# A change to a kernel

A Trainium2 kernel in raw Bass. Each change is traced through the code before it is run; then its result is given, and at the end why.

## The inputs

From the reference program:

~~~python
D_MODEL = 1024
BATCH = 1
SEQ = 256
DEPTH = 1
N_META = 16
NORM_EPS = 1e-6
DA_HEADS = 8
DA_HEAD_DIM = 64
DA_V_DIM = 2 * DA_HEAD_DIM
DA_QK = DA_HEADS * 2 * DA_HEAD_DIM
DA_V = DA_HEADS * DA_V_DIM
Q_BLOCK = 128
ALIBI_SLOPES = tuple(2.0 ** (-8.0 * (h + 1) / DA_HEADS) for h in range(DA_HEADS))
DN_HEADS = 8
DN_HEAD_DIM = 128
DN_QK = DN_HEADS * DN_HEAD_DIM
DN_V = DN_HEADS * DN_HEAD_DIM
DN_CONV = 4
DN_CHUNK = 64
N_GROUPS = 4
EXPERTS_PER_GROUP = 8
N_EXPERTS = N_GROUPS * EXPERTS_PER_GROUP
D_EXPERT = 256
TOP_K = 2
IN_SIZES = (DA_QK, DA_QK, DA_V, DN_QK, DN_QK, DN_V, DN_V, DN_HEADS, DN_HEADS, D_MODEL, D_MODEL)
IN_OFFSETS = tuple(int(s) for s in np.cumsum(IN_SIZES)[:-1])
W_IN_COLS = int(sum(IN_SIZES))
kernel_name = "hybrid_diffattn_gdn_hmoe_block"
F32 = jnp.float32
~~~

The reference program's inputs, by name, type and shape:

~~~text
x: float32 [1, 256, 1024]
meta_tokens: float32 [16, 1024]
norm1_w: float32 [1, 1024]
w_in: float32 [1, 1024, 9232]
lambda_q1: float32 [1, 64]
lambda_k1: float32 [1, 64]
lambda_q2: float32 [1, 64]
lambda_k2: float32 [1, 64]
da_subln_w: float32 [1, 128]
dn_conv_w: float32 [1, 4, 3072]
dn_A_log: float32 [1, 8]
dn_dt_bias: float32 [1, 8]
dn_norm_w: float32 [1, 128]
w_branch_attn: float32 [1, 1024, 1024]
w_branch_dn: float32 [1, 1024, 1024]
w_out: float32 [1, 1024, 1024]
norm2_w: float32 [1, 1024]
router_group_w: float32 [1, 1024, 4]
router_group_b: float32 [1, 4]
router_expert_w: float32 [1, 1024, 32]
router_expert_b: float32 [1, 32]
expert_w_gate: float32 [1, 32, 1024, 256]
expert_w_up: float32 [1, 32, 1024, 256]
expert_w_down: float32 [1, 32, 256, 1024]
final_norm_w: float32 [1024]
~~~

## The kernel

This version passes the check below. Parts that the changes do not touch are left out, as marked.

~~~python
from contextlib import ExitStack
import math
import concourse.bass as bass
from concourse import mybir
P = 128
D = 1024
NC = D // P
META = 16
SEQ = 256
L = META + SEQ
TT = SEQ // P
H = 8
SCALE = 64 ** -0.5
LAMBDA_INIT = 0.8 - 0.6 * math.exp(-0.3 * 0)
EPS = 1e-6
NEG = -1e30
CONV = 4
N_GROUPS, PER_GROUP, N_EXPERTS, D_EXPERT = 4, 8, 32, 256
EPB = 4
N_BATCH = N_EXPERTS // EPB
CAP = P // EPB
UNIT = 2048
SLOTS = 12
NEXTRA = 4
NSS = 3 * H
F32 = mybir.dt.float32
F32R = mybir.dt.float32r
I32 = mybir.dt.int32
ALU = mybir.AluOpType
ACT = mybir.ActivationFunctionType
AX = mybir.AxisListType.X
W_COL = dict(aq=0, ak=1024, av=2048, dq=3072, dk=4096, dv=5120, gate=6144, ga=7184, gb=8208)
BA_COL = 7168
KINDS = ["ak", "av", "aq", "dq", "dk", "dv", "gate", "ga", "ya", "gb", "yd", "out"]
TILES = [(kind, j) for kind in KINDS for j in range(8)]
FIRST = {kind: 8 * i for i, kind in enumerate(KINDS)}
SPLIT = [n for n, (kind, _) in enumerate(TILES) if kind not in ("ya", "out")]
AHEAD = 3
NSPLIT = AHEAD + 2
TSLOTS = 6
N_UNITS = len(TILES) // 2
V_NORM1, V_SUBLN, V_DNW, V_NORM2, V_CONV = 0, 8, 9, 10, 18
N_VEC = V_CONV + CONV * 3 * H
def hybrid_block(nc, x, meta_tokens, norm1_w, w_in, lambda_q1, lambda_k1, lambda_q2, lambda_k2, da_subln_w,
                 dn_conv_w, dn_A_log, dn_dt_bias, dn_norm_w, w_branch_attn, w_branch_dn, w_out, norm2_w,
                 router_group_w, router_group_b, router_expert_w, router_expert_b, expert_w_gate,
                 expert_w_up, expert_w_down, final_norm_w, out, dbg=None):
    with ExitStack() as ctx:
        def sem(name):
            return ctx.enter_context(nc.semaphore(name))
        FLOATS = 53100
        base = -(-nc.sbuf_base // 64) * 64
        arena = nc.alloc_sbuf_tensor_at("arena", [P, FLOATS], F32, offset=base)
        bank = [ctx.enter_context(nc.psum_tensor(f"bank{i}", [P, 512], F32)) for i in range(8)]
        top = [0]
        def at(start, *shape):
            n = math.prod(shape)
            ap = arena[:, start:start + n]
            if len(shape) == 2:
                return ap.rearrange("p (a b) -> p a b", b=shape[1])
            if len(shape) == 3:
                return ap.rearrange("p (a b c) -> p a b c", b=shape[1], c=shape[2])
            return ap
        def rounded(name, start, a, b, kind=F32R):
            t = nc.alloc_sbuf_tensor_at(name, [P, a * b], kind, offset=base + 4 * start)
            return t[:, :].rearrange("p (a b) -> p a b", b=b)
        def new(*shape):
            start = top[0]
            top[0] += math.prod(shape)
            assert top[0] <= FLOATS, top[0]
            return at(start, *shape)
# ... lines 72 to 76 left out
        S = at(spare + 4 * SEQ, H, P)
# ... lines 78 to 90 left out
        NCOL = 2 * H + 1
        blog, alog, dtb, eA, beta, g, sp, tmp17 = (new(NCOL) for _ in range(8))
# ... lines 93 to 110 left out
        NPREP = 3
# ... lines 112 to 119 left out
        NACC = 3
# ... lines 121 to 129 left out
        NB = 8
# ... lines 131 to 143 left out
        junk = new(D)
        lgT = new(SEQ)
        ssq_part = new(TT, 4)
        lg, me, me2, eq, e1, e2 = new(TT, 36), new(TT, 32), new(TT, 32), new(TT, 32), new(TT, 32), new(TT, 32)
        cum, comb, asg, rank, ovf = new(TT, 32), new(TT, 32), new(TT, 32), new(TT, 32), new(TT, 32)
        gsel, gd, pen, pen_cum = new(TT, 4), new(TT, 4), new(TT, 4), new(TT, 4)
        sc = new(12, TT)
        pick, pickw = new(TT, EPB, CAP), new(TT, EPB, CAP)
        pickT = new(TT, P)
        xg = new(NC, P)
        sil, hid, hidT = new(D_EXPERT), new(D_EXPERT), new(2, P)
        dsb = new(D)
        ovcnt = new(2)
        ovi = new(1).bitcast(I32)
        ftmp = new(SEQ)
        fhT = new(2, SEQ)
        result = u2
        after_experts = -(-top[0] // 8) * 8
        extra = [at(yaT_start, UNIT)] + [at(after_experts + i * UNIT, UNIT) for i in range(NEXTRA - 1)]
        assert after_experts >= zone + 4096 and after_experts + 3 * UNIT <= FLOATS
        x_in, vec_in, wba_in, small_in = sem("x_in"), sem("vec_in"), sem("wba_in"), sem("small_in")
        h_in, norms_in, stored = sem("h_in"), sem("norms_in"), sem("stored")
        slot_in = [sem(f"slot_in{i}") for i in range(SLOTS)]
        extra_in = [sem(f"extra_in{i}") for i in range(NEXTRA)]
        ident_ready, const_ready = sem("ident_ready"), sem("const_ready")
        vec_T, vec_ready = sem("vec_T"), sem("vec_ready")
        ssq_ready, var_ready, rstd_ready, xn_ready = sem("ssq_ready"), sem("var_ready"), sem("rstd_ready"), sem("xn_ready")
        xT_ready, uT_ready = sem("xT_ready"), sem("uT_ready")
        ba_ready, ba_meta_ready, ba_spread, ba_logits = sem("ba_ready"), sem("ba_meta_ready"), sem("ba_spread"), sem("ba_logits")
        g_exp, g_ready, gc_ready, gc_copied, gate_cols = sem("g_exp"), sem("g_ready"), sem("gc_ready"), sem("gc_copied"), sem("gate_cols")
        cols_dve, lam_dot, lam_exp = sem("cols_dve"), sem("lam_dot"), sem("lam_exp")
        tile_ready, tile_copied, mixed = sem("tile_ready"), sem("tile_copied"), sem("mixed")
        tr_ready, tr_copied = sem("tr_ready"), sem("tr_copied")
        qz_ready, scores_ready, biased, nmax_ready, exp_ready, w_ready = (sem("qz_ready"), sem("scores_ready"), sem("biased"), sem("nmax_ready"), sem("exp_ready"), sem("w_ready"))
        o_ready, osq_ready, oss_ready = sem("o_ready"), sem("osq_ready"), sem("oss_ready")
        conv_ready, csig, silu_ready, csq_ready, css_ready, rs_ready, qk_ready, spread_ready, o_copied = (sem("conv_ready"), sem("csig"), sem("silu_ready"), sem("csq_ready"), sem("css_ready"), sem("rs_ready"), sem("qk_ready"), sem("spread_ready"), sem("o_copied"))
        gate_ready = sem("gate_ready")
        w_hi_ready, w_lo_dve, w_lo_pool, u_hi, u_lo = sem("w_hi_ready"), sem("w_lo_dve"), sem("w_lo_pool"), sem("u_hi"), sem("u_lo")
        yd_hi_ready, yd_lo_ready = sem("yd_hi_ready"), sem("yd_lo_ready")
        dn_pe = [sem("dn_pe_a"), sem("dn_pe_b")]
        dn_dve = [sem("dn_dve_a"), sem("dn_dve_b")]
        dn_act = [sem("dn_act_a"), sem("dn_act_b")]
        dn_pool = [sem("dn_pool_a"), sem("dn_pool_b")]
        dec_masked = [sem("dec_masked_a"), sem("dec_masked_b")]
        dve_step, act_step, pool_step = sem("dve_step"), sem("act_step"), sem("pool_step")
        ssq2_ready, var2_ready, rstd2_ready, u2_scaled, u2_ready, hT_ps, hT_ready = (
            sem(n) for n in ("ssq2_ready", "var2_ready", "rstd2_ready", "u2_scaled", "u2_ready", "hT_ps", "hT_ready"))
        lgT_ps, lgT_ready, f_u2T_ps, f_u2T = sem("lgT_ps"), sem("lgT_ready"), sem("f_u2T_ps"), sem("f_u2T")
        logits_ready, r_exp_in, r_exp, assigned, ranked, routed = (sem("logits_ready"), sem("r_exp_in"), sem("r_exp"), sem("assigned"), sem("ranked"), sem("routed"))
        rank_ready, ovf_ready, ov_sum, ov_flag = sem("rank_ready"), sem("ovf_ready"), sem("ov_sum"), sem("ov_flag")
# ... lines 194 to 196 left out
        slot_used, pick_made, hid_step, f_step = sem("slot_used"), sem("pick_made"), sem("hid_step"), sem("f_step")
# ... lines 198 to 202 left out
        w_gate_v = expert_w_gate[0].rearrange("e (c p) f -> c p e f", p=P)
        w_up_v = expert_w_up[0].rearrange("e (c p) f -> c p e f", p=P)
        w_down_v = expert_w_down[0].rearrange("e (c p) n -> c p e n", p=P)
# ... lines 206 to 209 left out
        def unit(u):
            return ring[:, u % TSLOTS, :].rearrange("p (c n) -> p c n", c=NC)
        def low_by_pool(q):
            return FIRST["dq"] <= q < FIRST["gate"] and q % 3 != 0
        def wait_split(eng, q):
            eng.wait_ge(w_hi_ready, q + 1)
            mine = [i for i in range(q + 1) if low_by_pool(i) == low_by_pool(q)]
            eng.wait_ge(w_lo_pool if low_by_pool(q) else w_lo_dve, len(mine))
        def split_source(eng, q):
            n = SPLIT[q]
            u, half = divmod(n, 2)
            eng.wait_ge(slot_in[u % TSLOTS], 16 * (u // TSLOTS + 1))
            if q >= NSPLIT:
                eng.wait_ge(tile_ready, SPLIT[q - NSPLIT] + 1)
            return unit(u)[:, :, half * P:(half + 1) * P]
        def split_high(q):
            nc.scalar.activation(w_hi[q % NSPLIT], split_source(nc.scalar, q), ACT.Copy).then_inc(w_hi_ready, 1)
        def split_low(eng, q):
            src = split_source(eng, q)
            eng.wait_ge(w_hi_ready, q + 1)
            eng.tensor_tensor(w_lo[q % NSPLIT], src, w_hi[q % NSPLIT].bitcast(F32), ALU.subtract).then_inc(
                w_lo_pool if low_by_pool(q) else w_lo_dve, 1)
        def splits_at(n):
            if n not in SPLIT:
                return []
            q = SPLIT.index(n)
            return [q + AHEAD] if q + AHEAD < len(SPLIT) else []
        def row(v, n):
            return v.rearrange("a n -> (a n)").unsqueeze(0).broadcast_to([P, n])
        def ring_gu(c, odd):
            return (extra[c] if odd and c < NEXTRA else ring[:, c, :]).rearrange("p (e m f) -> p e m f", e=EPB, m=2)
        def ring_down(half, fc):
            return ring[:, NC + 2 * half + fc, :].rearrange("p (e n) -> p e n", e=EPB)
        TOKENS = [slice(META + t * P, META + (t + 1) * P) for t in range(TT)] + [slice(0, META)]
        BY_DVE = ("ya", "yd", "out")
        def wait_tile_out(eng, n):
            kind = TILES[n][0]
            same = [i for i in range(n + 1) if (TILES[i][0] in BY_DVE) == (kind in BY_DVE)]
            eng.wait_ge(mixed if kind in BY_DVE else tile_copied, len(same))
        ATT_UNITS = H * TT
        SLOTS_A = 24 + 2
        SPREAD = [H + h for h in range(H)] + list(range(H)) + [2 * H + h for h in range(H)]
        N_DN = 2 * H
        def spread_bank(k):
            return bank[(2, 3, 5, 6)[k % 4] if k < N_DN else (5, 6)[k % 2]]
        def spread_at(m):
            return SPREAD[4 * (m - 22):min(4 * (m - 21), N_DN)] if m >= 22 else []
        def merge_rows(a, width):
            return a.unsqueeze(2).broadcast_to([P, a.shape[1], width])
        TR = []
        for h in range(H):
            TR.append(("v", h))
        for m in range(SLOTS_A):
            if 2 <= m < ATT_UNITS + 2:
                TR.append(("w", m - 2))
            if m >= 16 + 2 and m - 2 < 24:
                TR.append(("dv", m - 2 - 16))
        TR_NO = {k: i for i, k in enumerate(TR)}
        STEPS = ["s0", "s1", "s2", "s3", "s4", "s5", "s6", "s7", "x1", "t1", "x2", "t2", "x3", "t3", "w", "v", "o", "q"]
        META_STEPS = ["s0", "s1", "s2", "s3", "s4", "s5", "s6", "s7", "w", "m"]
        DN = [("meta", 0, s) for s in META_STEPS]
# ... lines 271 to 273 left out
        WORKS = {
# ... lines 275 to 279 left out
        def works(engine, key):
            t, _, s = key
            if t == "meta":
                if engine == "pool":
                    return s == "s2"
                if engine in ("dve", "act") and s == "w":
                    return engine == "dve"
            if engine == "dve" and s == "o":
                return t == 0
            return s in WORKS[engine]
        def done(engine, key, before=False):
            chain = [k for k in DN if k[1] == key[1]]
            upto = chain.index(key) + (0 if before else 1)
            return sum(works(engine, k) for k in chain[:upto])
        def wait_step(eng, engine, key, before=False):
            sems = {"pe": dn_pe, "dve": dn_dve, "act": dn_act, "pool": dn_pool}[engine]
            n = done(engine, key, before)
            if n:
                eng.wait_ge(sems[key[1]], n)
        every, first_half, rest = slice(None), slice(0, H // 2), slice(H // 2, H)
        RESULTS = [[(every, every, slice(0, SEQ - P)), (every, first_half, slice(SEQ - P, SEQ))],
                   [(every, rest, slice(SEQ - P, SEQ))]]
        AFTER = 4
        filler = list(range(FIRST["dq"] + SLOTS_A, FIRST["yd"] - AFTER))
        after = list(range(FIRST["yd"] - AFTER, FIRST["yd"]))
        MIX_ORDER = []
# ... lines 306 to 317 left out
        BEHIND = []
# ... lines 319 to 335 left out
        def _(sp):
# ... lines 337 to 339 left out
            for u in range(N_UNITS):
                kind, j = TILES[2 * u]
                if u >= TSLOTS:
# ... lines 343 to 346 left out
                    else:
                        sp.wait_ge(tile_ready, n + 2)
                src = branch_v[kind] if kind in branch_v else w_in_v
                c0 = (0 if kind in branch_v else W_COL[kind]) + j * P
                sp.dma_start(unit(u), src[:, :, c0:c0 + 2 * P]).then_inc(slot_in[u % TSLOTS], 16)
                if u == TSLOTS - 1:
                    for i, v in enumerate((lambda_q1, lambda_k1, lambda_q2, lambda_k2)):
                        sp.dma_start(lam_in[:, i, :], row(v, 64)).then_inc(small_in, 16)
                    for t in range(TT):
                        sp.dma_start(dtb[:, t * H:(t + 1) * H], row(dn_dt_bias, H)).then_inc(small_in, 16)
                        sp.dma_start(eA[:, t * H:(t + 1) * H], row(dn_A_log, H)).then_inc(small_in, 16)
                if u == N_UNITS - 2:
                    sp.wait_ge(tile_ready, FIRST["gb"] + 8)
                    for t in range(TT):
                        sp.dma_start(h_tok[:, t, :], x[0, t * P:(t + 1) * P, :]).then_inc(h_in, 16)
            def load_chunk(b, odd, s):
                signal = (extra_in if odd and s < NEXTRA else slot_in)[s]
                if s < NC:
                    sp.dma_start(ring_gu(s, odd)[:, :, 0, :], w_gate_v[s, :, bass.ds(b * EPB, EPB), :]).then_inc(signal, 16)
                    sp.dma_start(ring_gu(s, odd)[:, :, 1, :], w_up_v[s, :, bass.ds(b * EPB, EPB), :]).then_inc(signal, 16)
                else:
                    half, fc = divmod(s - NC, 2)
                    sp.dma_start(ring_down(half, fc), w_down_v[fc, :, bass.ds(b * EPB, EPB), half * 512:(half + 1) * 512]).then_inc(signal, 16)
            def wait_tiles(s):
                n = 2 * (N_UNITS - TSLOTS + s)
                if s >= TSLOTS:
                    sp.wait_ge(tile_ready, FIRST["out"])
                elif n in SPLIT:
                    wait_split(sp, SPLIT.index(n))
                    wait_split(sp, SPLIT.index(n + 1))
                else:
                    sp.wait_ge(tile_ready, n + 2)
            out_slots = [u % TSLOTS for u in range(FIRST["out"] // 2, N_UNITS)]
            for s in [s for s in range(SLOTS) if s not in out_slots] + out_slots:
                wait_tiles(s)
                load_chunk(0, False, s)
            for s in range(SLOTS):
                if s < NEXTRA:
                    sp.wait_ge(tile_ready, FIRST["out"] if s < 2 else len(TILES))
                else:
                    sp.wait_ge(slot_used, s + 1)
                load_chunk(1, True, s)
            with sp.Fori(0, N_BATCH // 2 - 1) as pair:
                for odd in (False, True):
                    for s in range(SLOTS):
                        sp.wait_ge(slot_used, (2 * pair + odd + (0 if s < NEXTRA else 1)) * SLOTS + s + 1)
                        load_chunk(2 * pair + 2 + odd, odd, s)
            sp.wait_ge(ov_flag, 1)
            beyond = sp.value_load(ovi[0:1, 0:1], min_val=0, max_val=2 * SEQ)
            with sp.If(beyond > 0):
                with sp.Fori(0, N_EXPERTS) as e:
                    sp.wait_ge(combined, N_BATCH)
                    sp.wait_ge(f_y, e * 4 + 1)
                    sp.dma_start(unit(0), w_gate_e[:, bass.ds(e, 1), :, :].rearrange("p a c f -> p (a c) f")).then_inc(f_in, 16)
                    sp.dma_start(unit(1), w_up_e[:, bass.ds(e, 1), :, :].rearrange("p a c f -> p (a c) f")).then_inc(f_in, 16)
                    sp.dma_start(f_down, w_down_e[:, bass.ds(e, 1), :, :].rearrange("p a c f -> p (a c) f")).then_inc(f_in, 16)
            for t in range(TT):
                sp.wait_ge(out_ready, t + 1)
                sp.dma_start(out[0, t * P:(t + 1) * P, :], result[:, t, :]).then_inc(stored, 16)
            sp.wait_ge(stored, 16 * TT)
        @block.gpsimd
        def _(pool):
            n_step = [0]
            def link(ins):
                n_step[0] += 1
                ins.then_inc(pool_step, 1)
                pool.wait_ge(pool_step, n_step[0])
            def select(o, i, pattern, op, fill, base, mult):
                return pool.affine_select(out=o, in_=i, pattern=pattern, compare_op=op, fill=fill,
                                          base=base, channel_multiplier=mult)
# ... lines 417 to 429 left out
            def blocks(dst, src, size, fill=0.0):
                v = dst.rearrange("p (b s) -> p b s", s=size)
                w = src.rearrange("p (b s) -> p b s", s=size)
                link(select(v, w, [[-size, P // size], [0, size]], ALU.is_ge, fill, 0, 1))
                link(select(v, v, [[size, P // size], [0, size]], ALU.is_ge, fill, size - 1, -1))
# ... lines 435 to 520 left out
            pool.wait_ge(rank_ready, 1)
            pool.tensor_scalar(eq, rank, float(CAP), None, ALU.is_ge).then_inc(routed, 1)
            pool.wait_ge(routed, 1)
            pool.tensor_tensor(ovf, eq, comb, ALU.mult).then_inc(ovf_ready, 1)
        @block.tensor
        def _(pe):
# ... lines 527 to 537 left out
            def ba_logit_products():
                pe.wait_ge(wba_in, 16)
                for t in range(3):
                    rows, c0 = (P, META + t * P) if t < TT else (META, 0)
                    for c in range(NC):
                        last = pe.matmul(bank[2][0:rows, 16 * t:16 * t + 16], uT[:, c, c0:c0 + rows], w_ba[:, c, :],
                                         start=(c == 0), stop=(c == NC - 1))
                last.then_inc(ba_ready, 1)
            def tile(n):
# ... lines 547 to 563 left out
                elif kind == "out":
                    t = j % 2
                    pe.wait_ge(mixed, 2 * NC)
                    for c in range(NC):
                        last = pe.matmul(ps[:, 0:SEQ], mixT[:, c, t * P:(t + 1) * P], unit(u)[:, c, :],
                                         start=(c == 0), stop=(c == NC - 1))
                else:
# ... lines 571 to 576 left out
                    for c in range(NC):
                        for i, (a, b) in enumerate(((hi, s_hi), (hi, s_lo), (lo, s_hi))):
                            last = pe.matmul(ps[:, 0:b.shape[2]], a[:, c, :], b[:, c, :],
                                             start=(c == 0 and i == 0), stop=(c == NC - 1 and i == 2))
                last.then_inc(tile_ready, 1)
            def tr_free(key):
                k = TR_NO[key]
                if k:
                    pe.wait_ge(tr_copied, k)
            def tr_values(h, key, src, with_meta):
                tr_free(key)
                if with_meta:
                    pe.transpose(bank[4][0:META, 0:P], src[:, 0:META], ident)
                for t in range(TT):
                    last = pe.transpose(bank[4][:, (t + 1) * P:(t + 2) * P], src[:, META + t * P:META + (t + 1) * P], ident)
                last.then_inc(tr_ready, 1)
            for n in range(FIRST["aq"]):
# ... lines 594 to 599 left out
                if n == 3:
                    pe.wait_ge(const_ready, 1)
                    pe.wait_ge(ba_meta_ready, 1)
                    pe.matmul(bank[3][:, 0:16], spread16[0:META, :], ba_meta[0:META, :], start=True, stop=True).then_inc(ba_spread, 1)
                if n >= FIRST["av"] + 1:
                    h = n - 1 - FIRST["av"]
                    wait_tile_out(pe, n - 1)
                    tr_values(h, ("v", h), vtmp[:, h % 2, :], True)
            for n in range(FIRST["aq"], FIRST["dq"]):
# ... lines 609 to 612 left out
                if n == FIRST["aq"] + 1:
# ... lines 614 to 617 left out
                    pe.matmul(bank[5][:, 17:33], ones, g[:, real], start=True, stop=True)
                    pe.matmul(bank[5][:, 33:34], block16, g[:, own], start=True, stop=True).then_inc(gc_ready, 1)
            def att_scores(i):
                h, t = divmod(i, TT)
                nk = META + (t + 1) * P
                pe.wait_ge(qz_ready, i + 1)
                if i:
                    pe.wait_ge(biased, i)
                for m in range(2):
                    last = pe.matmul(bank[2 + m][:, 0:nk], qz[:, i % NPREP, m, :], akT[:, h, 0:nk], start=True, stop=True)
                last.then_inc(scores_ready, 1)
            def att_turn(i):
                h, t = divmod(i, TT)
                pe.wait_ge(w_ready, i + 1)
                tr_free(("w", i))
                w = prob[:, i % 2, 0, :]
                pe.transpose(bank[4][0:META, 0:P], w[:, 0:META], ident)
                for k in range(t + 1):
                    last = pe.transpose(bank[4][:, (k + 1) * P:(k + 2) * P], w[:, META + k * P:META + (k + 1) * P], ident)
                last.then_inc(tr_ready, 1)
# ... lines 638 to 650 left out
            def row_sums(i, src, n):
                return pe.matmul(bank[7][0:NSS, 0:n], one_of[:, NSS - 1 - i:2 * NSS - 1 - i], src,
                                 start=(i == 0), stop=(i == NSS - 1))
            def att_ss(h):
                pe.wait_ge(osq_ready, h + 1)
                row_sums(2 * H + h, osq, SEQ).then_inc(oss_ready, 1)
            def conv_ss(c):
                pe.wait_ge(csq_ready, c + 1)
                row_sums(c, csq[:, c % 2, :], L).then_inc(css_ready, 1)
            def spread(k):
                if k == 0:
                    pe.wait_ge(rs_ready, 1)
                if k < 4:
                    pe.wait_ge(biased, ATT_UNITS)
                    pe.wait_ge(o_copied, H)
                    pe.wait_ge(osq_ready, H)
                else:
                    pe.wait_ge(qk_ready, k - 3 if k < N_DN else k - 1)
                pe.matmul(spread_bank(k)[:, 0:L], ident[:, SPREAD[k]:SPREAD[k] + 1].broadcast_to([P, P]), rs_rows,
                          start=True, stop=True).then_inc(spread_ready, 1)
            for m in range(SLOTS_A):
                tile(FIRST["dq"] + m)
# ... lines 673 to 688 left out
            def dn(t, c, s):
                w = work[c]
                X, Y, Z = (bank[2 + 3 * c + i][:, :].rearrange("p (h i) -> p h i", h=4) for i in range(3))
# ... lines 692 to 698 left out
                def each(o, lhsT, rhs, start=True, stop=True):
                    for h in range(n):
                        last = pe.matmul(o[:, h, :], lhsT(h), rhs(h), start=start, stop=stop)
                    return last
# ... lines 703 to 785 left out
            def piece_turn(i):
                pe.wait_ge(mixed, 16 + 2 * (i + 1))
                if i >= 2:
                    pe.wait_ge(hT_ready, i - 1)
                for k in range(2):
                    for t in range(TT):
                        last = pe.transpose(bank[4 + i % 2][:, (2 * k + t) * P:(2 * k + t + 1) * P],
                                            h_tok[:, t, (2 * i + k) * P:(2 * i + k + 1) * P], ident)
                last.then_inc(hT_ps, 1)
            def piece_logits(i):
                pe.wait_ge(norms_in, 16 * 6)
                pe.wait_ge(hT_ready, i + 1)
                for c in (2 * i, 2 * i + 1):
                    last = pe.matmul(bank[6][0:36, 0:SEQ], r_w[:, c, :], u2T[:, c, :], start=(c == 0), stop=(c == NC - 1))
                if i == 3:
                    last.then_inc(lgT_ps, 1)
            def piece_seed(t, i):
                return pe.matmul(bank[2 * t + i // 2][:, (i % 2) * 256:(i % 2 + 1) * 256], ident,
                                 h_tok[:, t, i * 256:(i + 1) * 256], start=(i % 2 == 0), stop=False, skip_group_check=True)
# ... lines 805 to 830 left out
            def batch(pair, odd):
# ... lines 832 to 850 left out
                pe.wait_ge(picked, b + 1)
                pe.wait_ge(ov_flag, 1)
                for t in range(TT):
                    last = pe.transpose(bank[5][:, t * P:(t + 1) * P], pickw[:, t].rearrange("p e s -> p (e s)"), ident)
# ... lines 855 to 860 left out
                for half in range(2):
                    for fc in range(2):
                        s = NC + 2 * half + fc
                        pe.wait_ge(slot_in[s], b * 16 + 16)
                        for e in range(EPB):
                            last = pe.matmul(bank[6 + half][CAP * e:CAP * (e + 1), :], hidT[:, fc, CAP * e:CAP * (e + 1)],
                                             ring_down(half, fc)[:, e, :], start=(fc == 0), stop=(fc == 1),
                                             tile_position=(0, CAP * e))
                        last.then_inc(slot_used, 1)
                for half in range(2):
                    pe.wait_ge(down_a if half == 0 else down_d, b + 1)
                    for t in range(TT):
                        last = pe.matmul(bank[2 * t + half][:, :], pickT[:, t, :], dsb[:, half * 512:(half + 1) * 512],
# ... lines 874 to 879 left out
            with pe.If(beyond > 0):
# ... lines 881 to 888 left out
                with pe.Fori(0, N_EXPERTS) as e:
                    pe.wait_ge(f_in, e * 48 + 48)
                    for fc in range(2):
                        pe.wait_ge(f_hT, e * 2 + fc + 1)
                        for k in range(2):
                            for c in range(NC):
# ... lines 895 to 909 left out
        def _(act):
# ... lines 911 to 917 left out
            def link(ins):
                n_step[0] += 1
                ins.then_inc(act_step, 1)
                act.wait_ge(act_step, n_step[0])
            act.wait_ge(x_in, 16 * 3)
            squares = at(zone, 3, D)
            for t in range(4):
                if t < 3:
                    rows = P if t < TT else META
                    act.activation(squares[0:rows, t, :], xin[0:rows, t, :], ACT.Square, accum_out=ssq[0:rows, t:t + 1]).then_inc(ssq_ready, 1)
                if t:
                    rows = P if t - 1 < TT else META
# ... lines 930 to 932 left out
            def decay_logs():
                act.wait_ge(ba_logits, 1)
                act.wait_ge(const_ready, 1)
                act.activation(beta, blog, ACT.Exp, scale=-1.0)
                act.activation(eA, eA, ACT.Exp)
                link(act.activation(sp, tmp17, ACT.Exp, scale=-1.0))
                act.activation(sp, sp, ACT.Ln, bias=c_one).then_inc(g_exp, 1)
            def decay_exps():
                act.wait_ge(gc_copied, 2)
                act.activation(egc, gc2[:, 0, :], ACT.Exp)
                act.activation(egt, gc2[:, 1, :], ACT.Exp)
                act.activation(kdec, kdec, ACT.Exp).then_inc(gate_cols, 1)
            def tile_out(n):
                kind, j = TILES[n]
                if kind in BY_DVE:
                    return
                act.wait_ge(tile_ready, n + 1)
                ps = bank[n % 2]
                if kind == "ak":
# ... lines 952 to 992 left out
            for t in range(3):
                act.wait_ge(uT_ready, t + 1)
                act.activation(uT_hi[:, :, TOKENS[t]], uT[:, :, TOKENS[t]], ACT.Copy).then_inc(u_hi, 1)
            for n in range(FIRST["dq"]):
                for q in splits_at(n):
# ... lines 998 to 1001 left out
                if n == 2:
                    act.wait_ge(lam_dot, 1)
                    act.activation(lam[:, 2:4], lam[:, 0:2], ACT.Exp).then_inc(lam_exp, 1)
                if n == 8:
                    decay_logs()
                if n == FIRST["aq"] + 4:
                    decay_exps()
            def att_exp(i):
                h, t = divmod(i, TT)
                nk = META + (t + 1) * P
                act.wait_ge(nmax_ready, i + 1)
                for m in range(2):
                    last = act.activation(prob[:, i % 2, m, 0:nk], prob[:, i % 2, m, 0:nk], ACT.Exp, scale=SCALE,
                                          bias=nmax[:, i % 2, m:m + 1], accum_out=rsum[:, i % 2, m:m + 1])
                last.then_inc(exp_ready, 1)
            def att_sq(h):
                act.wait_ge(o_ready, 2 * h + 2)
                act.wait_ge(o_copied, h + 1)
                if h:
                    act.wait_ge(oss_ready, h)
                act.activation(osq, bank[5 + h % 2][:, 0:SEQ], ACT.Square).then_inc(osq_ready, 1)
            def conv_sig(c):
                act.wait_ge(conv_ready, c + 1)
                if c >= 2:
                    act.wait_ge(silu_ready, c - 1)
                act.activation(sg[:, c % 2, :], acc[:, c % NACC, :], ACT.Tanh).then_inc(csig, 1)
            def conv_sq(c):
                act.wait_ge(silu_ready, c + 1)
                if c >= 2:
                    act.wait_ge(css_ready, c - 1)
                act.activation(csq[:, c % 2, :], (dqT if c < H else dkT)[:, c % H, :], ACT.Square).then_inc(csq_ready, 1)
            def roots():
                act.preload_act_table_set("natural_log_exp_and_others")
                act.wait_ge(css_ready, 16)
                act.wait_ge(oss_ready, H)
                link(act.activation(rs_rows[0:NSS, :], bank[7][0:NSS, 0:L], ACT.Ln, bias=c_mean_eps[0:NSS, :]))
                act.activation(rs_rows[0:NSS, :], rs_rows[0:NSS, :], ACT.Exp, scale=-0.5, bias=c_rs[0:NSS, :]).then_inc(rs_ready, 1)
# ... lines 1039 to 1059 left out
            def dn(t, c, s):
# ... lines 1061 to 1063 left out
                X, Y, Z = (bank[2 + 3 * c + i][:, :].rearrange("p (h i) -> p h i", h=4) for i in range(3))
# ... lines 1065 to 1118 left out
            act.dma_start(norm2_b, row(norm2_w, D)).then_inc(norms_in, 16)
            act.dma_start(fnorm_b, final_norm_w.unsqueeze(0).broadcast_to([P, D])).then_inc(norms_in, 16)
            act.dma_start(r_w[:, :, 0:4], router_group_w[0].rearrange("(c p) n -> p c n", p=P)).then_inc(norms_in, 16)
            act.dma_start(r_w[:, :, 4:36], router_expert_w[0].rearrange("(c p) n -> p c n", p=P)).then_inc(norms_in, 16)
            act.dma_start(r_b[:, 0:4], row(router_group_b, 4)).then_inc(norms_in, 16)
            act.dma_start(r_b[:, 4:36], row(router_expert_b, 32)).then_inc(norms_in, 16)
            def root(into, ready, src, k):
                link(act.activation(into[:, k:k + 1], src[:, k:k + 1], ACT.Ln))
                act.activation(into[:, k:k + 1], into[:, k:k + 1], ACT.Exp, scale=-0.5).then_inc(ready, 1)
            act.preload_act_table_set("natural_log_exp_and_others")
            for i in range(4):
                act.wait_ge(mixed, 16 + 2 * (i + 1))
                for t in range(TT):
                    last = act.activation(junk[:, t * 256:(t + 1) * 256] if i % 2 else junk[:, 512 + t * 256:768 + t * 256],
                                          h_tok[:, t, i * 256:(i + 1) * 256], ACT.Square, accum_out=ssq_part[:, t, i:i + 1])
                link(last)
            act.wait_ge(act_step, n_step[0])
            act.sem_inc(ssq2_ready, 1)
            act.wait_ge(var2_ready, 1)
            link(act.activation(rstd[:, 0:TT], ssq[:, 0:TT], ACT.Ln))
            act.activation(rstd[:, 0:TT], rstd[:, 0:TT], ACT.Exp, scale=-0.5).then_inc(rstd2_ready, 1)
            act.wait_ge(rstd2_ready, 1)
            for t in range(TT):
                act.activation(u2[:, t, :], h_tok[:, t, :], ACT.Copy, scale=rstd[:, t:t + 1]).then_inc(u2_scaled, 1)
            act.wait_ge(r_exp_in, 1)
            act.activation(gd, gd, ACT.Exp).then_inc(r_exp, 1)
            act.wait_ge(r_exp_in, 2)
            act.activation(sc[:, 4, :], sc[:, 4, :], ACT.Exp).then_inc(r_exp, 1)
            act.wait_ge(ov_sum, 1)
            link(act.activation(junk[:, 0:TT * 32], bank[5][:, 0:TT * 32], ACT.Copy, accum_out=ovcnt[:, 0:1]))
            act.activation(ovi, ovcnt[:, 0:1], ACT.Copy).then_inc(ov_flag, 1)
            with act.Fori(0, N_BATCH) as b:
                act.wait_ge(gathered, b * 3 + 2)
                act.activation(xg[:, 0:4, :], bank[6][:, :].rearrange("p (c i) -> p c i", i=P), ACT.Copy).then_inc(xg_a, 1)
                act.wait_ge(slot_used, b * SLOTS + NC)
                act.activation(sil, bank[4][:, 0:D_EXPERT], ACT.Tanh, scale=0.5).then_inc(g_sig, 1)
                act.wait_ge(slot_used, b * SLOTS + NC + 2)
                act.activation(dsb[:, 0:512], bank[6][:, :], ACT.Copy).then_inc(down_a, 1)
            beyond = act.value_load(ovi[0:1, 0:1], min_val=0, max_val=2 * SEQ)
            with act.If(beyond > 0):
                with act.Fori(0, N_EXPERTS) as e:
                    for fc in range(2):
                        act.wait_ge(f_h, e * 2 + fc + 1)
                        act.activation(ftmp, bank[4][:, 0:SEQ], ACT.Tanh, scale=0.5).then_inc(f_sig, 1)
                act.wait_ge(f_sum, N_EXPERTS * 4 + 1)
            act.preload_act_table_set("natural_log_exp_and_others")
            act.wait_ge(combined, N_BATCH)
            for t in range(TT):
                if t:
# ... lines 1168 to 1176 left out
        def _(dve):
            n_step = [0]
            def link(ins):
                n_step[0] += 1
                ins.then_inc(dve_step, 1)
                dve.wait_ge(dve_step, n_step[0])
            def mark(ins):
                n_step[0] += 1
                ins.then_inc(dve_step, 1)
            def follow():
                dve.wait_ge(dve_step, n_step[0])
            tt, ts, stt = dve.tensor_tensor, dve.tensor_scalar, dve.scalar_tensor_tensor
            for t in range(4):
# ... lines 1190 to 1193 left out
                if t:
                    rows = P if t - 1 < TT else META
                    dve.wait_ge(rstd_ready, t)
                    ts(xin[0:rows, t - 1, :], xin[0:rows, t - 1, :], rstd[0:rows, t - 1:t], None, ALU.mult).then_inc(xn_ready, 1)
            dve.wait_ge(vec_T, 1)
            dve.tensor_copy(vec[:, 0:V_CONV], bank[0][:, 0:V_CONV])
            ts(vec[:, V_CONV:N_VEC], bank[0][:, V_CONV:N_VEC], 0.5, None, ALU.mult).then_inc(vec_ready, 1)
            split_low(dve, 0)
            dve.wait_ge(vec_ready, 1)
            def low_of_tokens(t):
                dve.wait_ge(uT_ready, t + 1)
                dve.wait_ge(u_hi, t + 1)
                tt(uT_lo[:, :, TOKENS[t]], uT[:, :, TOKENS[t]], uT_hi[:, :, TOKENS[t]].bitcast(F32), ALU.subtract).then_inc(u_lo, 1)
# ... lines 1207 to 1221 left out
            def lambda_dots():
                dve.wait_ge(small_in, 16 * 8)
                dve.wait_ge(const_ready, 1)
                for v in (dtb, eA):
                    link(dve.tensor_tensor_reduce(tmp17[:, 0:H], v[:, 0:H], own_head, 1.0, 0.0, ALU.mult, ALU.add, v[:, own]))
                dve.tensor_tensor_reduce(lam_in[:, 0, :], lam_in[:, 0, :], lam_in[:, 1, :], 1.0, 0.0, ALU.mult, ALU.add, lam[:, 0:1])
                dve.tensor_tensor_reduce(lam_in[:, 2, :], lam_in[:, 2, :], lam_in[:, 3, :], 1.0, 0.0, ALU.mult, ALU.add, lam[:, 1:2]).then_inc(lam_dot, 1)
            def logits_out():
                dve.wait_ge(ba_ready, 1)
                dve.tensor_copy(ba_meta[0:META, :], bank[2][0:META, 32:48]).then_inc(ba_meta_ready, 1)
                ba = bank[2][:, 0:32].rearrange("p (t k) -> p t k", t=TT)
                dve.tensor_copy(blog[:, 0:16].rearrange("p (t h) -> p t h", t=TT), ba[:, :, 0:H])
                dve.tensor_copy(alog[:, 0:16].rearrange("p (t h) -> p t h", t=TT), ba[:, :, H:16])
            def logits_of_meta():
                dve.wait_ge(ba_spread, 1)
                link(dve.tensor_tensor_reduce(tmp17[:, 0:H], bank[3][:, 0:H], own_head, 1.0, 0.0, ALU.mult, ALU.add, blog[:, own]))
                link(dve.tensor_tensor_reduce(tmp17[:, 0:H], bank[3][:, H:16], own_head, 1.0, 0.0, ALU.mult, ALU.add, alog[:, own]))
                link(tt(alog, alog, dtb, ALU.add))
                stt(tmp17, alog, -1.0, alog, ALU.mult, ALU.max).then_inc(ba_logits, 1)
                dve.wait_ge(lam_exp, 1)
                link(stt(lam[:, 4:5], lam[:, 2:3], -1.0, lam[:, 3:4], ALU.mult, ALU.add))
                link(ts(lam[:, 5:6], lam[:, 4:5], -LAMBDA_INIT, None, ALU.add))
            def decays():
                dve.wait_ge(g_exp, 1)
                link(ts(beta, beta, 1.0, None, ALU.add))
                link(dve.reciprocal(beta, beta))
                ts(nbeta, beta, -1.0, None, ALU.mult)
                link(stt(sp, alog, 0.0, sp, ALU.max, ALU.add))
                stt(g, sp, -1.0, eA, ALU.mult, ALU.mult).then_inc(g_ready, 1)
            def decay_sums():
                dve.wait_ge(gc_ready, 1)
                dve.tensor_copy(gc2.rearrange("p a b -> p (a b)"), bank[5][:, 0:2 * NCOL]).then_inc(gc_copied, 1)
                dve.wait_ge(gc_copied, 1)
                ts(ngc, gc2[:, 0, :], -1.0, None, ALU.mult)
                tt(kdec, gc2[:, 1, :], gc2[:, 0, :], ALU.subtract).then_inc(gc_copied, 1)
            def decay_products():
                dve.wait_ge(gate_cols, 1)
                tt(begc, beta, egc, ALU.mult).then_inc(gate_cols, 1)
            def split_lows(n):
                for q in splits_at(n):
                    if not low_by_pool(q):
                        split_low(dve, q)
# ... lines 1264 to 1291 left out
            def silu(c):
                dve.wait_ge(csig, c + 1)
                s_ = sg[:, c % 2, :]
                a = acc[:, c % NACC, :]
                if c == 0:
                    dve.wait_ge(xT_ready, 3)
                dst = dqT[:, c, :] if c < H else dkT[:, c - H, :] if c < 2 * H else a
                stt(dst, s_, 1.0, a, ALU.add, ALU.mult).then_inc(silu_ready, 1)
# ... lines 1300 to 1312 left out
            def att_bias(i):
# ... lines 1314 to 1323 left out
                dve.wait_ge(biased, i + 1)
                ts(nmax[:, i % 2, :], mx[:, i % 2, :], -SCALE, None, ALU.mult).then_inc(nmax_ready, 1)
            def att_w(i):
                h, t = divmod(i, TT)
                nk = META + (t + 1) * P
                dve.wait_ge(exp_ready, i + 1)
                r = rinv[:, i % 2, :]
                link(dve.reciprocal(r, rsum[:, i % 2, :]))
                link(ts(r[:, 1:2], r[:, 1:2], minus_lambda, None, ALU.mult))
                a, b = prob[:, i % 2, 0, 0:nk], prob[:, i % 2, 1, 0:nk]
                link(ts(b, b, r[:, 1:2], None, ALU.mult))
                stt(a, a, r[:, 0:1], b, ALU.mult, ALU.add).then_inc(w_ready, 1)
            def tile_out(n):
                kind, j = TILES[n]
                ps = bank[n % 2][:, 0:SEQ]
                if kind in ("gate", "ga", "gb"):
# ... lines 1340 to 1347 left out
                    return
                dve.wait_ge(tile_ready, n + 1)
                if kind == "ya":
                    last = tt(gaT[:, j, :], ps, gaT[:, j, :], ALU.mult)
# ... lines 1352 to 1354 left out
                else:
# ... lines 1356 to 1358 left out
                    last = tt(piece, ps, piece, ALU.add)
                last.then_inc(mixed, 1)
            def att_keep(h):
                dve.wait_ge(o_ready, 2 * h + 2)
                dve.tensor_copy(yaT[:, h, :], bank[5 + h % 2][:, 0:SEQ]).then_inc(o_copied, 1)
# ... lines 1364 to 1382 left out
            def dn(t, c, s):
# ... lines 1384 to 1386 left out
                X, Y, Z = (bank[2 + 3 * c + i][:, :].rearrange("p (h i) -> p h i", h=4)[:, 0:1 if t == "meta" else 4, :] for i in range(3))
# ... lines 1388 to 1397 left out
                if s == "s0":
                    mask = causal_add16 if t == "meta" else causal_add
                    tt(b(0), X, mask.unsqueeze(1).broadcast_to([P, n, P]), ALU.add).then_inc(dec_masked[c], 1)
                    wait_step(dve, "act", (t, c, s))
                    link(tt(b(1), Y, b(0), ALU.mult))
# ... lines 1403 to 1460 left out
            def piece_out(i):
                dve.wait_ge(hT_ps, i + 1)
                tt(u2T[:, 2 * i:2 * i + 2, :], bank[4 + i % 2][:, :].rearrange("p (c i) -> p c i", c=2),
                   vec[:, V_NORM2 + 2 * i:V_NORM2 + 2 * i + 2].unsqueeze(2).broadcast_to([P, 2, SEQ]), ALU.mult).then_inc(hT_ready, 1)
# ... lines 1465 to 1486 left out
            def first(into, equal, n):
                keep, count = (keep4, pen_cum) if n == 4 else (keep32, cum)
                flat = lambda a: a.rearrange("p t k -> p (t k)")
                link(dve.tensor_tensor_scan(flat(count), flat(keep), flat(equal), 0.0, ALU.mult, ALU.add))
                link(stt(into, count, 1.0, equal, ALU.is_equal, ALU.mult))
# ... lines 1492 to 1579 left out
_INS = ['x', 'meta_tokens', 'norm1_w', 'w_in', 'lambda_q1', 'lambda_k1', 'lambda_q2', 'lambda_k2', 'da_subln_w',
# ... lines 1581 to 1583 left out
_OUTS = [((1, SEQ, D), 'float32')]
def kernel(**inputs):
# ... lines 1586 to 1591 left out
    for name in _INS:
        a = _np.ascontiguousarray(inputs[name])
        arrays[f"in_{name}_dram"] = a
        args.append(nc.dram_tensor(f"in_{name}_dram", a.shape, _mybir.dt.from_np(a.dtype), kind="ExternalInput").ap())
    for i, (shape, dtype) in enumerate(_OUTS):
        dt = _mybir.dt.from_np(_np.dtype(dtype))
        args.append(nc.dram_tensor(f"out_{i}_dram", shape, dt, kind="ExternalOutput").ap())
# ... lines 1599 to 1603 left out
~~~

## The check

Each version is built for the chip and then run in the instruction-level simulator with its race detector on. The run must end, and the outputs must be finite and agree with the reference within bounds. A version can fail by a data race, a semaphore race, a deadlock, NaN or inf, wrong values, a read of memory that it has not written, or a refusal by the build. The simulator fills memory that was never written with NaN and refuses most reads of bytes that still belong to an earlier tile. The race detector takes semaphore waits and drains, with what follows from them, as order. Queue order serves between TensorE's matmuls and transposes, except in the row-tile case below; on another engine it does not order a compute instruction's write after an earlier compute instruction's read, whatever the distance. It also counts as data races, when nothing orders them, two engines on one PSUM bank and 32-partition quadrant, reads included; two matmuls from different row tiles of one tiling mode into one bank and quadrant; and two Pool instructions in which different Q7 cores both read or both write the same 16 partitions, the cores being counted from each operand's start partition. A wait on an engine's compute instruction covers its earlier compute instructions. Most reads of SBUF or PSUM bytes last written under another tensor's name are refused, padding included.

## Change 1, to the kernel above

~~~diff
--- before.py
+++ after.py
@@ -15,7 +15,7 @@
 EPS = 1e-6
 NEG = -1e30
 CONV = 4
-N_GROUPS, PER_GROUP, N_EXPERTS, D_EXPERT = 4, 8, 32, 256
+PER_GROUP, N_EXPERTS, D_EXPERT = 8, 32, 256
 EPB = 4
 N_BATCH = N_EXPERTS // EPB
 CAP = P // EPB
@@ -44,7 +44,7 @@
 def hybrid_block(nc, x, meta_tokens, norm1_w, w_in, lambda_q1, lambda_k1, lambda_q2, lambda_k2, da_subln_w,
                  dn_conv_w, dn_A_log, dn_dt_bias, dn_norm_w, w_branch_attn, w_branch_dn, w_out, norm2_w,
                  router_group_w, router_group_b, router_expert_w, router_expert_b, expert_w_gate,
-                 expert_w_up, expert_w_down, final_norm_w, out, dbg=None):
+                 expert_w_up, expert_w_down, final_norm_w, out):
     with ExitStack() as ctx:
         def sem(name):
             return ctx.enter_context(nc.semaphore(name))
@@ -153,7 +153,7 @@
         xg = new(NC, P)
         sil, hid, hidT = new(D_EXPERT), new(D_EXPERT), new(2, P)
         dsb = new(D)
-        ovcnt = new(2)
+        ovcnt = new(1)
         ovi = new(1).bitcast(I32)
         ftmp = new(SEQ)
         fhT = new(2, SEQ)
@@ -171,7 +171,7 @@
         xT_ready, uT_ready = sem("xT_ready"), sem("uT_ready")
         ba_ready, ba_meta_ready, ba_spread, ba_logits = sem("ba_ready"), sem("ba_meta_ready"), sem("ba_spread"), sem("ba_logits")
         g_exp, g_ready, gc_ready, gc_copied, gate_cols = sem("g_exp"), sem("g_ready"), sem("gc_ready"), sem("gc_copied"), sem("gate_cols")
-        cols_dve, lam_dot, lam_exp = sem("cols_dve"), sem("lam_dot"), sem("lam_exp")
+        lam_dot, lam_exp = sem("lam_dot"), sem("lam_exp")
         tile_ready, tile_copied, mixed = sem("tile_ready"), sem("tile_copied"), sem("mixed")
         tr_ready, tr_copied = sem("tr_ready"), sem("tr_copied")
         qz_ready, scores_ready, biased, nmax_ready, exp_ready, w_ready = (sem("qz_ready"), sem("scores_ready"), sem("biased"), sem("nmax_ready"), sem("exp_ready"), sem("w_ready"))
@@ -254,8 +254,6 @@
             return bank[(2, 3, 5, 6)[k % 4] if k < N_DN else (5, 6)[k % 2]]
         def spread_at(m):
             return SPREAD[4 * (m - 22):min(4 * (m - 21), N_DN)] if m >= 22 else []
-        def merge_rows(a, width):
-            return a.unsqueeze(2).broadcast_to([P, a.shape[1], width])
         TR = []
         for h in range(H):
             TR.append(("v", h))
@@ -359,14 +357,14 @@
                     sp.wait_ge(tile_ready, FIRST["gb"] + 8)
                     for t in range(TT):
                         sp.dma_start(h_tok[:, t, :], x[0, t * P:(t + 1) * P, :]).then_inc(h_in, 16)
-            def load_chunk(b, odd, s):
+            def load_chunk(first_expert, odd, s):
                 signal = (extra_in if odd and s < NEXTRA else slot_in)[s]
                 if s < NC:
-                    sp.dma_start(ring_gu(s, odd)[:, :, 0, :], w_gate_v[s, :, bass.ds(b * EPB, EPB), :]).then_inc(signal, 16)
-                    sp.dma_start(ring_gu(s, odd)[:, :, 1, :], w_up_v[s, :, bass.ds(b * EPB, EPB), :]).then_inc(signal, 16)
+                    sp.dma_start(ring_gu(s, odd)[:, :, 0, :], w_gate_v[s, :, bass.ds(first_expert, EPB), :]).then_inc(signal, 16)
+                    sp.dma_start(ring_gu(s, odd)[:, :, 1, :], w_up_v[s, :, bass.ds(first_expert, EPB), :]).then_inc(signal, 16)
                 else:
                     half, fc = divmod(s - NC, 2)
-                    sp.dma_start(ring_down(half, fc), w_down_v[fc, :, bass.ds(b * EPB, EPB), half * 512:(half + 1) * 512]).then_inc(signal, 16)
+                    sp.dma_start(ring_down(half, fc), w_down_v[fc, :, bass.ds(first_expert, EPB), half * 512:(half + 1) * 512]).then_inc(signal, 16)
             def wait_tiles(s):
                 n = 2 * (N_UNITS - TSLOTS + s)
                 if s >= TSLOTS:
@@ -377,20 +375,39 @@
                 else:
                     sp.wait_ge(tile_ready, n + 2)
             out_slots = [u % TSLOTS for u in range(FIRST["out"] // 2, N_UNITS)]
-            for s in [s for s in range(SLOTS) if s not in out_slots] + out_slots:
+            for s in range(SLOTS):
+                if s not in out_slots:
+                    wait_tiles(s)
+                    load_chunk(0, False, s)
+            sp.wait_ge(mixed, 2 * NC)
+            for s in range(2):
+                load_chunk(EPB, True, s)
+            for s in out_slots:
                 wait_tiles(s)
                 load_chunk(0, False, s)
-            for s in range(SLOTS):
-                if s < NEXTRA:
-                    sp.wait_ge(tile_ready, FIRST["out"] if s < 2 else len(TILES))
-                else:
-                    sp.wait_ge(slot_used, s + 1)
-                load_chunk(1, True, s)
+            sp.wait_ge(tile_ready, len(TILES))
+            for s in range(2, NEXTRA):
+                load_chunk(EPB, True, s)
+            def load_first(first_expert, odd, used):
+                for s in range(NEXTRA):
+                    sp.wait_ge(slot_used, used * SLOTS + s + 1)
+                    load_chunk(first_expert, odd, s)
+            def load_rest(first_expert, odd, used):
+                for s in range(NEXTRA, NC):
+                    sp.wait_ge(slot_used, used * SLOTS + s + 1)
+                    load_chunk(first_expert, odd, s)
+                for half in range(2):
+                    sp.wait_ge(slot_used, used * SLOTS + NC + 2 * half + 2)
+                    for fc in (1, 0):
+                        load_chunk(first_expert, odd, NC + 2 * half + fc)
             with sp.Fori(0, N_BATCH // 2 - 1) as pair:
-                for odd in (False, True):
-                    for s in range(SLOTS):
-                        sp.wait_ge(slot_used, (2 * pair + odd + (0 if s < NEXTRA else 1)) * SLOTS + s + 1)
-                        load_chunk(2 * pair + 2 + odd, odd, s)
+                load_first((2 * pair + 2) * EPB, False, 2 * pair)
+                load_rest((2 * pair + 1) * EPB, True, 2 * pair)
+                load_first((2 * pair + 3) * EPB, True, 2 * pair + 1)
+                load_rest((2 * pair + 2) * EPB, False, 2 * pair + 1)
+            for s in range(NEXTRA, SLOTS):
+                sp.wait_ge(slot_used, (N_BATCH - 2) * SLOTS + s + 1)
+                load_chunk((N_BATCH - 1) * EPB, True, s)
             sp.wait_ge(ov_flag, 1)
             beyond = sp.value_load(ovi[0:1, 0:1], min_val=0, max_val=2 * SEQ)
             with sp.If(beyond > 0):
@@ -1131,9 +1148,9 @@
                 for t in range(TT):
                     last = act.activation(junk[:, t * 256:(t + 1) * 256] if i % 2 else junk[:, 512 + t * 256:768 + t * 256],
                                           h_tok[:, t, i * 256:(i + 1) * 256], ACT.Square, accum_out=ssq_part[:, t, i:i + 1])
-                link(last)
-            act.wait_ge(act_step, n_step[0])
-            act.sem_inc(ssq2_ready, 1)
+                if i < 3:
+                    link(last)
+            last.then_inc(ssq2_ready, 1)
             act.wait_ge(var2_ready, 1)
             link(act.activation(rstd[:, 0:TT], ssq[:, 0:TT], ACT.Ln))
             act.activation(rstd[:, 0:TT], rstd[:, 0:TT], ACT.Exp, scale=-0.5).then_inc(rstd2_ready, 1)
@@ -1145,8 +1162,8 @@
             act.wait_ge(r_exp_in, 2)
             act.activation(sc[:, 4, :], sc[:, 4, :], ACT.Exp).then_inc(r_exp, 1)
             act.wait_ge(ov_sum, 1)
-            link(act.activation(junk[:, 0:TT * 32], bank[5][:, 0:TT * 32], ACT.Copy, accum_out=ovcnt[:, 0:1]))
-            act.activation(ovi, ovcnt[:, 0:1], ACT.Copy).then_inc(ov_flag, 1)
+            link(act.activation(junk[:, 0:TT * 32], bank[5][:, 0:TT * 32], ACT.Copy, accum_out=ovcnt))
+            act.activation(ovi, ovcnt, ACT.Copy).then_inc(ov_flag, 1)
             with act.Fori(0, N_BATCH) as b:
                 act.wait_ge(gathered, b * 3 + 2)
                 act.activation(xg[:, 0:4, :], bank[6][:, :].rearrange("p (c i) -> p c i", i=P), ACT.Copy).then_inc(xg_a, 1)
~~~

### Trace

1. The hunks, in the diff's order.
   - Constant `N_GROUPS` is dropped.
   - The `dbg=None` parameter is dropped.
   - `ovcnt = new(2)` becomes `new(1)`, so `ovi`, `ftmp`, `fhT` and perhaps `after_experts` shift.
   - Semaphore `cols_dve` is dropped.
   - `merge_rows` is dropped.
   - `load_chunk` takes a first expert instead of a batch number.
   - The SP prologue and the expert loop are reordered. They touch `ring`, `extra`, `slot_in`, `extra_in`, `slot_used`, `mixed` and `tile_ready`.
   - On ACT, `ssq2_ready` is raised by the last Square instead of by a `sem_inc` after a wait.
   - On ACT, the overflow count uses `ovcnt` whole.

2. Removed names. No printed line uses `N_GROUPS`, `dbg`, `cols_dve` or `merge_rows` after the change. The left-out lines could use them, including those of `kernel` that make the call, so the printed text cannot settle that. In the printed lines, removing `cols_dve` takes away no wait and no increment.

3. `ovcnt` with one float. `at(start, 1)` returns `arena[:, start:start + 1]`, a [P, 1] operand, which is what `ovcnt[:, 0:1]` was. The ACT Copy accumulates into it, `link` waits, and the next Copy reads it into `ovi`, so the read follows the write. Column 1 has no printed user. `top` falls by one float. `after_experts` is rounded up to 8, so it either stays or drops by 8, and it remains at or above `top`. The upper assert gets looser. `after_experts >= zone + 4096` could only break at an exact boundary, and `zone` is left out. Alignment of `ovi` remains a multiple of 4 bytes.

4. Prologue, first loop. `FIRST["out"]` is 88 and `N_UNITS` is 48, so `out_slots` is 44..47 mod 6 = 2, 3, 4, 5. Slots 0, 1, 6..11 load first: slot 0 has n = 84 and waits `tile_ready` 86; slot 1 waits 88; slots 6..11 wait 88. These are unchanged.

5. Do the early loads of `extra[0]` and `extra[1]` lose an ordering? The old wait was `tile_ready` 88. The new one is `sp.wait_ge(mixed, 2 * NC)`, which is 16. `mixed` is raised only by DVE's `last.then_inc(mixed, 1)` for ya, yd and out. The out matmuls themselves wait for 16, so the first 16 counts are ya and yd. The DVE handling tile 87 has waited `tile_ready` 88, so 16 implies 88. SP has also already passed 88 for slots 6..11. The new order is stronger, and it additionally covers DVE's reads up to the yd mix.

6. Can that wait hang? All 48 unit loads and the `h_tok` loads were issued earlier in SP's program, so ya, yd and out need nothing behind the `mixed` wait. The out slots then wait 90, 92, 94, 96, and `tile_ready` 96 precedes `extra[2]` and `extra[3]` as before. This closes.

7. Loop trip `pair` = 0. `load_first(8, False, 0)` waits `slot_used` 1..4 and writes batch 2's chunks to ring 0..3. Batch 0 has read them, since each `slot_used` comes from that chunk's last matmul; the Trainium skill states that matmuls start and complete in program order. `load_rest(4, True, 0)` waits 5..8 and writes batch 1's chunks 4..7 to the shared ring. For half 0 it waits 8 + 0 + 2 = 10 and loads slots 9 then 8; for half 1 it waits 12 and loads 11 then 10. PE's order for the down part is half, then fc, so 10 covers slots 8 and 9, and 12 covers 10 and 11. `load_first(12, True, 1)` waits 13..16 and rewrites `extra` for batch 3. `load_rest(8, False, 1)` waits 17..20, 22 and 24.

8. Middle trip 1: batch 4 first part at 25..28, batch 3 rest at 29..32, 34, 36, batch 5 first part at 37..40, batch 4 rest at 41..44, 46, 48. Last trip 2: batch 6 first part at 49..52, batch 5 rest up to 60, batch 7 first part at 61..64, batch 6 rest up to 72. The tail loads batch 7's slots 4..11 at 72 + s + 1 = 77..84 with first expert 28. Every batch from 0 to 7 gets every chunk exactly once; experts 0, 4, ..., 28 match.

9. Could SP and PE wait on each other? At `pair` = 0 SP waits on batch 0 chunks 0..3, which were loaded in the prologue. Batch 1 needs its rest, issued after waits that batch 0 alone satisfies. Batch 2's first part is issued ahead of those, on counts 1..4 that come earlier still. The waits increase along SP's program: 1..4, 5..8, 10, 12, 13..16, and so on. Each needs only chunks loaded earlier. No cycle appears.

10. Are the per-slot semaphore counts altered? Ring 0..3 still receives batches 0, 2, 4, 6, `extra` 1, 3, 5, 7, and slots 4..11 receive all eight in order. PE's printed `pe.wait_ge(slot_in[s], b * 16 + 16)` fits slots 8..11. Swapping fc order touches two different semaphores. A reload is issued only after the PE has used the earlier load, so two loads of one slot never share a count in flight. The gate/up waits are in the left-out part of `batch`, but the sequence they see is the same.

11. ACT `ssq2_ready`. For i = 0, 1, 2 `link(last)` stays; for i = 3 the second Square raises `ssq2_ready` directly. The increment sits on the producing instruction, and a wait on it covers the earlier Squares, so all of `ssq_part` is ordered. Writes to `junk[:, 0:512]` at i = 3 follow those of i = 1 through its link. `n_step` is one lower, and `link` counts consistently afterwards.

12. What relied on ACT's removed wait? Next, ACT waits `var2_ready`, whose DVE producer is in left-out lines; the variance needs `ssq_part`, which `ssq2_ready` guards. The later Copy into `junk` comes after `var2_ready` and several more DVE waits. The count of 1 is as before.

13. Weighing. Everything traced in print closes. The riskiest new access is the write of `extra[0]` over the yaT bytes before the out tiles finish; `sp.wait_ge(mixed, 2 * NC)` closes it, since tile 87's DVE step had waited for `tile_ready` 88. What remains is only unseen users of deleted names and the `zone` assert. The forecast is a pass.

Verdict before the run: it passes the check (chance of passing: 88 in 100).

### Result

The version passed the check.

## Why change 1 passed

A near version failed with a data race:

~~~text
RaceCondition: Single-core race (core 0)
WRITE(arena_49) without proper synchronization with prior op READ(arena_49) which is DVE instruction #569, but this WRITE is only synchronized with DVE instructions through #567. The current op is SDMA packets on HWDGE queue of SP (qSPDynamicHW) engines 0,1,2,3,4,5,6,7,8,9,10,11,12,13,14,15 (#73 on engine 0).
Prior Instruction I-7155 : DVE TensorTensor wait:S[dve_step]>=147 out=[dt.float32@arena_49_set+51816:[[53100, 128], [1, 256]]] in=[dt.float32@arena_49_set+51816:[[53100, 128], [1, 256]], dt.float32@arena_49_set+39528:[[53100, 128], [1, 256]]] op=AluOpType.add  update:S[mixed]++1
[cut]
~~~

From that version to this one (the hunks that bear on the fault; 9 others are left out):

~~~diff
--- before.py
+++ after.py
@@ -382,6 +380,7 @@
                     wait_tiles(s)
                     load_chunk(0, False, s)
+            sp.wait_ge(mixed, 2 * NC)
             for s in range(2):
-                load_chunk(1, True, s)
+                load_chunk(EPB, True, s)
             for s in out_slots:
                 wait_tiles(s)
~~~

The change moves SP's loads of `extra[0]` and `extra[1]` ahead of the out-slot loads. In the kernel before the change, program order kept them behind `wait_tiles` for the out slots, so `tile_ready` had reached 96. The out matmuls also run only after `pe.wait_ge(mixed, 2 * NC)`.

The new order loses that cover and replaces it with `sp.wait_ge(mixed, 2 * NC)`. Each `mixed` increment sits on DVE's mixing instruction, so 16 counts mean the ya and yd mixing has finished.

The near version differs here by lacking that line. Before the early loads, its strongest printed tile wait is `tile_ready` 88 (slots 6 to 11), which counts PE tiles and not DVE reads. The message shows that gap: an SP DMA WRITE to `arena_49` against a READ by DVE #569, ordered only through #567. The prior op is an arena-only add with `update:S[mixed]++1`, so likely a yd mix in the left-out lines of `tile_out`. Which of its operands overlaps which `extra` buffer is not printed.

The rule comes from the check's text: semaphore waits, and what follows from them, are order. The printed hunk's other difference, `EPB` for `1`, only changes an argument; by the diff's heading, the 9 hunks left out do not bear on the fault. On the chip: not run.

The trace in hindsight. Step 5 decided it, naming the `mixed` wait, but it also contains a false comparison: "The new order is stronger, and it additionally covers DVE's reads". The old loads followed `wait_tiles` up to `tile_ready` 96, and the out matmuls had waited for `mixed` 16, so those reads were covered before.

Step 4: "slot 0 has n = 84 and waits `tile_ready` 86; slot 1 waits 88". Tiles 84 to 87 are yd, which is in `SPLIT`, so both slots call `wait_split` instead (slot 0: `w_hi_ready` 77 and 78).

Step 13 credits tile 87's `tile_ready` 88 wait; what protects is that `mixed` is raised by the reading instruction.

Steps 7 and 10 rested on left-out gate/up lines of `batch`. The pass settles the deleted names of step 2 and the `zone` assert of step 3.

To carry over. When DMA loads into reused memory move earlier, list every wait they stood behind in program order. Then check that a remaining wait covers the last reader of those bytes, by counting it or through what follows from the wait, and does not merely cover the engine that fed that reader.
